# A change to a kernel

A Trainium2 kernel in raw Bass. Each change is traced through the code before it is run; then its result is given, and at the end why.

## The inputs

From the reference program:

~~~python
D_MODEL = 1024
BATCH = 1
SEQ = 128
DEPTH = 1
DEC_BATCH = 1
DEC_SEQ = 512
PAST_LEN = 256
GRID_W = 64
NA_HEADS = 8
HEAD_DIM = 64
NA_WIDTH = NA_HEADS * HEAD_DIM
WIN_ROWS = 8
WIN_COLS = 16
POOL_WINDOWS = (2, 4, 8, 16)
N_POOL_GROUPS = 4
POOL_GROUP_DIM = 128
POOL_WIDTH = N_POOL_GROUPS * POOL_GROUP_DIM
POOL_OUT_DIM = D_MODEL // N_POOL_GROUPS
N_EXPERTS = 16
CAPACITY_FACTOR = 2
D_EXPERT = 2752
N_MOD = 6
Q_BLOCK = 128
IN_WIDTH = 3 * NA_WIDTH + POOL_WIDTH + 2 * D_MODEL
EPS = 1e-6
NEG_INF = -1e30
kernel_name = "hybrid_na_pool_ecmoe_diffusion_step"
_drawn_inputs = setup_inputs
def setup_inputs(seed: int = 0) -> dict:
    key = jax.random.key(seed)
    ks = jax.random.split(key, 24)
    def nrm(k, shape, s):
        return jax.random.normal(k, shape, jnp.float32) * s
    return {
        'x_prompt': nrm(ks[0], (BATCH, SEQ, D_MODEL), 1.0),
        'x_sample': nrm(ks[1], (DEC_BATCH, DEC_SEQ, D_MODEL), 1.0),
        'cache_k': nrm(ks[2], (DEC_BATCH, DEPTH, PAST_LEN, NA_HEADS, HEAD_DIM), 1.0),
        'cache_v': nrm(ks[3], (DEC_BATCH, DEPTH, PAST_LEN, NA_HEADS, HEAD_DIM), 1.0),
        'c': nrm(ks[4], (DEC_BATCH, D_MODEL), 1.0),
        'c_ctx': nrm(ks[5], (D_MODEL,), 1.0),
        'norm1_g': 1.0 + nrm(ks[6], (DEPTH, D_MODEL), 0.02),
        'norm2_g': 1.0 + nrm(ks[7], (DEPTH, D_MODEL), 0.02),
        'w_ada': nrm(ks[8], (DEPTH, D_MODEL, N_MOD * D_MODEL), 0.5 * D_MODEL ** -0.5),
        'b_ada': nrm(ks[9], (DEPTH, N_MOD * D_MODEL), 0.02),
        'w_in': nrm(ks[10], (DEPTH, D_MODEL, IN_WIDTH), D_MODEL ** -0.5),
        'q_norm_g': 1.0 + nrm(ks[11], (DEPTH, HEAD_DIM), 0.02),
        'k_norm_g': 1.0 + nrm(ks[12], (DEPTH, HEAD_DIM), 0.02),
        'rpb': nrm(ks[13], (DEPTH, NA_HEADS, 2 * WIN_ROWS - 1, 2 * WIN_COLS - 1), 0.1),
        'w_att_proj': nrm(ks[14], (DEPTH, NA_WIDTH, D_MODEL), NA_WIDTH ** -0.5),
        'w_pool': nrm(ks[15], (DEPTH, N_POOL_GROUPS, POOL_GROUP_DIM, POOL_OUT_DIM), POOL_GROUP_DIM ** -0.5),
        'pool_scale': 1.0 + nrm(ks[16], (DEPTH, D_MODEL), 0.02),
        'w_out': nrm(ks[17], (DEPTH, D_MODEL, D_MODEL), D_MODEL ** -0.5),
        'w_router': nrm(ks[18], (DEPTH, D_MODEL, N_EXPERTS), D_MODEL ** -0.5),
        'w_gate_e': nrm(ks[19], (DEPTH, N_EXPERTS, D_MODEL, D_EXPERT), D_MODEL ** -0.5),
        'w_up_e': nrm(ks[20], (DEPTH, N_EXPERTS, D_MODEL, D_EXPERT), D_MODEL ** -0.5),
        'w_down_e': nrm(ks[21], (DEPTH, N_EXPERTS, D_EXPERT, D_MODEL), D_EXPERT ** -0.5),
    }
def setup_inputs(seed=0):
    import zlib
    import numpy as np
    out = dict(_drawn_inputs(seed))
    spreads = {}
    factors = {'cache_k': 5.817,
     'cache_v': 4.794,
     'norm1_g': 2.865,
     'norm2_g': 8.0,
     'q_norm_g': 8.0,
     'k_norm_g': 3.116,
     'rpb': 200.0,
     'pool_scale': 8.0}
    for name, (base, spread) in spreads.items():
        noise = np.random.default_rng([zlib.crc32(name.encode()), seed]).standard_normal(out[name].shape)
        drawn = base * np.exp(spread * noise) if base else spread * noise
        out[name] = __import__('jax').numpy.asarray(drawn.astype(out[name].dtype))
    for name, factor in factors.items():
        out[name] = (out[name] * factor).astype(out[name].dtype)
    return out
~~~

## The kernel

This version passes the check below. Parts that the changes do not touch are left out, as marked.

~~~python
from contextlib import ExitStack
import numpy as np
import concourse.bass as bass
from concourse import mybir
D = 1024
KD = D // 128
LAT, CTX = 512, 128
TOK = LAT + CTX
NT = TOK // 128
GRID_W, GRID_R = 64, 8
H, DH = 8, 64
PAST = 256
NE = 16
F = 2752
CAP_L, CAP_C = 2 * LAT // NE, 2 * CTX // NE
SLOTS = CAP_L + CAP_C
FC = 512
NCH = -(-F // FC)
NFB = -(-F // 128)
RING = 6
SLOT = KD * 512
PIECE = SLOT // 2
WBUF = 3
STREAM = 3
EPS = 1e-6
UNITS = 4 * H
WINDOW_BASE = (0, 8, 24, 32)
BIAS_VARIANT = (0, 1, 1, 2)
POOL_HALO = 8
ADA1 = [("ada", n) for n in range(4)]
QKV = [("in", 1), ("in", 0), ("in", 2)]
GATES = [("in", n) for n in range(3, 8)]
ADA2 = [("ada", n) for n in range(4, 12)]
TAIL = [("att", 0), ("out", 0), ("out", 1)]
CHUNKS = ADA1 + QKV + GATES + ADA2 + TAIL
C_QKV, C_GATES, C_ADA2, C_TAIL = 4, 7, 12, 20
SLOT_OF = (0, 1, 2, 0) + (1, 0, 1) + (0, 1, 0, 1, 0) + (1, 0, 2, 1, 0, 2, 1, 0) + (2, 1, 0)
TILES = (NT - 1,) + tuple(range(NT - 1))
GATE1_END = C_QKV + 2
USES = [SLOT_OF.count(s) for s in range(RING)]
assert len(SLOT_OF) == len(CHUNKS)
def start(c):
    return 0 if c == 0 else F - (NCH - c) * FC
def width(c):
    return start(c + 1) - start(c) if c + 1 < NCH else FC
def fblocks(c):
    w = width(c)
    n = 128 if w % 128 == 0 else w // 2
    return [(f, n) for f in range(0, w, n)]
ORDER = [("gate", 0), ("up", 0)]
# ... lines 51 to 53 left out
PIECES = []
# ... lines 55 to 62 left out
NP = len(PIECES)
assert NP % WBUF == 0 and len(ORDER) % RING == 0
FIRST = {p[1:3]: min(i for i, q in enumerate(PIECES) if q[1:3] == p[1:3]) for p in PIECES}
LAST = {p[1:3]: max(i for i, q in enumerate(PIECES) if q[1:3] == p[1:3]) for p in PIECES}
SCALE_AT = 1
SCATTER_AT = 4
def step_kernel(nc, a, out):
    f32, f32r, u32 = mybir.dt.float32, mybir.dt.float32r, mybir.dt.uint32
    ALU = mybir.AluOpType
    ACT = mybir.ActivationFunctionType
    AX = mybir.AxisListType.X
    ds = bass.ds
    w_ada = a["w_ada"][0].rearrange("(k p) n -> p k n", p=128)
# ... lines 76 to 84 left out
    NR = H * 15 * 31
    with ExitStack() as ctx:
        top = [-(-nc.sbuf_base // 64) * 64]
        def place(name, offset, shape, dt=f32):
            return nc.alloc_sbuf_tensor_at(name, shape, dt, offset=offset)
        def sb(name, shape, dt=f32):
            n = 4 * int(np.prod(shape[1:]))
            top[0] += -(-n // 32) * 32
            return place(name, top[0] - -(-n // 32) * 32, shape, dt)
        def sem(name):
            return ctx.enter_context(nc.semaphore(name))
        rpb_pad = nc.dram_tensor("rpb_pad", [1, NR + 32], f32, kind="Internal").ap()
        xn_rows = nc.dram_tensor("xn_rows", [TOK, D], f32, kind="Internal").ap()
        x = sb("x", [128, NT, D])
        keep = sb("keep", [128, 128])
        vecT = sb("vecT", [128, 90])
        modT = sb("modT", [128, 48, 2])
        scale1 = sb("scale1", [128, 8, 2])
        scale2 = sb("scale2", [128, 8, 2])
        small = sb("small", [128, 160])
# ... lines 105 to 111 left out
        mixer = place("mixer", shared, [128, RING * SLOT + 2 * WBUF * PIECE])
# ... lines 113 to 115 left out
        misc = place("misc", behind, [128, 4640])
        hT_all = place("hT_all", behind + 4 * 4640, [128, KD, TOK])
# ... lines 118 to 132 left out
        gate2_row = sb("gate2_row", [SLOTS, D])
        assert max(top[0], end_of_mixer) <= nc.sbuf_usable_end
        slots = [ring[:, s * SLOT:(s + 1) * SLOT] for s in range(RING)]
        stream = [mixer[:, s * SLOT:(s + 1) * SLOT] for s in range(STREAM)]
        xe_f = y_f[:, 0:KD * SLOTS].rearrange("p (k s) -> p k s", s=SLOTS)
        def at(buf, start, *shape):
            n = 1
            for s in shape:
                n *= s
            v = buf[:, start:start + n]
            if len(shape) == 2:
                return v.rearrange("p (a b) -> p a b", b=shape[1])
            if len(shape) == 3:
                return v.rearrange("p (a b c) -> p a b c", b=shape[1], c=shape[2])
            return v
        ident = keep[:, 0:128]
# ... lines 149 to 184 left out
        mod_row = at(misc, 2048, 2, 512)
        q_apart = misc[:, 2048:4096].rearrange("p (b o h n) -> p b o h n", b=2, o=2, h=4)
        probsT = [at(misc, 1024, 512), at(misc, 1536, 512)]
        diag = at(misc, 3072, 4, 128)
        diag2 = [at(misc, 2048, 4, 128), at(misc, 2560, 4, 128)]
        gated = at(misc, 0, D)
        h2T = at(misc, 1024, KD, 128)
        square_junk = at(misc, 2048, D)
        mask = at(misc, 4096, 3, 32)
        pool_fix = at(misc, 4192, 4, 2, 8)
        ones = at(misc, 4256, 128)
        slot_sets = at(misc, 4384, 2, SLOTS)
        condT = at(misc, 4544, 2, KD)
        sigT = at(misc, 4560, 2 * KD)
        gT = at(misc, 4576, 1, 2)
        kg_row = at(mixer, 36352, DH)
        w_router = at(hT_all.rearrange("p k t -> p (k t)"), 0, KD, NE)
        xn2 = [at(hT_all.rearrange("p k t -> p (k t)"), 1024 * (1 + i), D) for i in range(2)]
        aff = at(hT_all.rearrange("p k t -> p (k t)"), 3072, NT, NE)
        affN = misc[0:NE, 0:TOK]
# ... lines 205 to 218 left out
        ps = ctx.enter_context(nc.psum_tensor("ps", [128, 8, 512], f32))
# ... lines 220 to 224 left out
        slot_loaded = [sem(f"slot_loaded{s}") for s in range(RING)]
# ... lines 226 to 229 left out
        cond_sig, cond_ready = sem("cond_sig"), sem("cond_ready")
        mod_done, mod_copied, mod_turned = sem("mod_done"), sem("mod_copied"), sem("mod_turned")
        mod_ready, q_spread = sem("mod_ready"), sem("q_spread")
        diag2_ready, row2_done = sem("diag2_ready"), sem("row2_done")
        past_turned, past_ready = sem("past_turned"), sem("past_ready")
        proj_done, qk_squared, qk_ms, qk_root = sem("proj_done"), sem("qk_squared"), sem("qk_ms"), sem("qk_root")
        qk_normed, qk_turned, qkT_ready = sem("qk_normed"), sem("qk_turned"), sem("qkT_ready")
# ... lines 237 to 247 left out
        branches_done, merged = sem("branches_done"), sem("merged")
        merged_high, merged_cut = sem("merged_high"), sem("merged_cut")
        out_high, out_cut = sem("out_high"), sem("out_cut")
        out_done, x2_ready, squared2, ms2_ready, root2 = (sem("out_done"), sem("x2_ready"), sem("squared2"),
                                                          sem("ms2_ready"), sem("root2"))
        xn2_ready, xn2_turned, h2_ready, logits_done = (sem("xn2_ready"), sem("xn2_turned"), sem("h2_ready"),
                                                        sem("logits_done"))
        max2_ready, exp2_ready, aff_ready, aff_turned = (sem("max2_ready"), sem("exp2_ready"), sem("aff_ready"),
                                                         sem("aff_turned"))
        best_ready, best_turned = sem("best_ready"), sem("best_turned")
        router_loaded = sem("router_loaded")
        rows_saved = [sem("rows_saved0"), sem("rows_saved1")]
        gate2_ready, iota_loaded = sem("gate2_ready"), sem("iota_loaded")
        dve_step, pool_step = sem("dve_step"), sem("pool_step")
# ... lines 262 to 270 left out
        def chunk_read(i):
            if i < C_QKV:
                return mod_done, i + 1
            if i < C_GATES:
                return proj_done, NT * (i - C_QKV + 1)
            if i < C_ADA2:
                return gate_done, 4 * (i - C_GATES + 1)
            if i < C_TAIL:
                return mod_done, C_QKV + i - C_ADA2 + 1
            return (branches_done, KD) if i == C_TAIL else (out_done, 2 * NT)
        def chunk_slot(i):
            return stream[SLOT_OF[i]].rearrange("p (k n) -> p k n", n=512)
        def chunk_there(i):
            return slot_loaded[SLOT_OF[i]], 16 * SLOT_OF[:i + 1].count(SLOT_OF[i])
        def expert_dst(j):
            kind, c = ORDER[j]
            n = D if kind == "down" else width(c)
            blocks = len(fblocks(c)) if kind == "down" else KD
            return slots[j % RING][:, 0:blocks * n].rearrange("p (b n) -> p b n", n=n)
        def load_expert(eng, e, j, free_at=None):
            kind, c = ORDER[j]
            dst = expert_dst(j)
            if free_at is not None:
                eng.wait_ge(lo_ready, free_at)
                eng.sem_inc(slots_refilled, 1)
            if kind == "down":
                n = fblocks(c)[0][1]
                dst = dst[0:n]
                src = w_down[ds(e, 1), start(c):start(c) + width(c), :].rearrange("e (b p) n -> (e p) b n", p=n)
            else:
                w = w_gate if kind == "gate" else w_up
                src = w[ds(e, 1), :, :, start(c):start(c) + width(c)].rearrange("e p k f -> (e p) k f")
            eng.dma_start(dst, src).then_inc(slot_loaded[j % RING], 16)
        def arrived(e, j):
            return e * (16 * (len(ORDER) // RING)) + 16 * (USES[j % RING] + j // RING + 1)
        def piece_shape(p):
            j, kind, c, b0, nb = PIECES[p]
            return (fblocks(c)[0][1], nb * D) if kind == "down" else (128, nb * width(c))
        def piece(p):
            j, kind, c, b0, nb = PIECES[p]
            return expert_dst(j)[0:piece_shape(p)[0], b0:b0 + nb, :].rearrange("p b n -> p (b n)")
        def pieces_before(j):
            return len([p for p in PIECES if p[0] < j])
        @block.sync
        def _(sp):
            def load_x(t):
                src = xs[t] if t < 4 else a["x_prompt"][0]
                sp.dma_start(x[:, t, :], src).then_inc(x_loaded[t], 16)
            sp.dma_start(rows[KD:2 * KD, :], a["c_ctx"].rearrange("(k p) -> k p", p=128)).then_inc(cond_loaded, 16)
            load_x(0)
            for i, (kind, n) in enumerate(CHUNKS):
                s = SLOT_OF[i]
                if i == C_ADA2 + 2:
                    sp.wait_ge(*chunk_read(C_ADA2 - 1))
                elif s in SLOT_OF[:i]:
                    last = max(j for j in range(i) if SLOT_OF[j] == s)
                    sp.wait_ge(*chunk_read(last))
                if kind == "att":
                    sp.dma_start(stream[s].rearrange("p (k n) -> p k n", n=D), w_att).then_inc(slot_loaded[s], 16)
                else:
                    w = {"ada": w_ada, "in": w_in, "out": w_out}[kind]
                    sp.dma_start(chunk_slot(i), w[:, :, n * 512:(n + 1) * 512]).then_inc(slot_loaded[s], 16)
                if i < 2:
                    load_x(2 * i + 1)
# ... lines 335 to 340 left out
                if i == C_QKV + 1:
                    sp.wait_ge(pad_written, 48)
                    for r in range(GRID_R):
                        for h in range(H):
                            src = bass.AP(rpb_pad.tensor, (h * 15 + 7 - r) * 31, [[1, 16], [31, GRID_R], [1, 48]])
                            sp.dma_start(rpb_wide[r:128:GRID_R, h], src).then_inc(wide_loaded, 16)
                if i == C_ADA2 + 2:
                    sp.dma_start(w_pool, a["w_pool"][0].rearrange("g p n -> p g n")).then_inc(pool_loaded, 16)
            sp.wait_ge(gate_done, 20)
            sp.dma_start(w_router, a["w_router"][0].rearrange("(k p) n -> p k n", p=128)).then_inc(router_loaded, 16)
            sp.wait_ge(branches_done, KD)
            load_expert(sp, 0, 2)
            sp.wait_ge(out_done, 2 * NT)
            for j in (0, 1, 3, 4, 5):
                load_expert(sp, 0, j)
            sp.wait_ge(best_ready, 1)
            sp.wait_ge(rows_saved[0], 16 * 3)
            sp.wait_ge(rows_saved[1], 16 * 2)
            sp.dma_start(iota[:, :], a["const_iota"]).then_inc(iota_loaded, 16)
            J = len(ORDER)
            with sp.Fori(0, NE - 1) as e:
# ... lines 362 to 366 left out
            for t in range(NT):
                sp.wait_ge(added, 1 + NE * 2 * NT + 2 * (t + 1))
                sp.dma_start(ys[t] if t < 4 else out["y_prompt"][0], x[:, t, :]).then_inc(stored, 16)
            sp.wait_ge(stored, 16 * (NT + 1))
            sp.wait_ge(kstate_stored, 16)
        @block.tensor
        def _(pe):
            mm, tr = nc.tensor.matmul, nc.tensor.transpose
            def chunk_arrived(i):
                pe.wait_ge(*chunk_there(i))
            def product(m, bank):
                i = m if m < C_QKV else C_ADA2 + m - C_QKV
                chunk_arrived(i)
                for k in range(KD):
                    last = mm(ps[0:2, bank, :], condT[:, :, k], chunk_slot(i)[:, k, :],
                              start=(k == 0), stop=(k == KD - 1))
                last.then_inc(mod_done, 1)
            def turn_modulation(m, bank, o):
                pe.wait_ge(mod_copied, m + 1)
                for b in range(4):
                    last = tr(ps[:, bank, o + 2 * b:o + 2 * b + 2], mod_row[0:2, m % 2, b * 128:(b + 1) * 128],
                              ident[0:2, 0:2])
                last.then_inc(mod_turned, 1)
            def turn_x(t):
                pe.wait_ge(x_normed, t + 1)
                if t >= 3:
                    pe.wait_ge(h_copied, t - 2)
                for k in range(KD):
                    last = tr(ps[:, 2 * (t % 3) + k // 4, k % 4 * 128:(k % 4 + 1) * 128],
                              xn[t % 2][:, k * 128:(k + 1) * 128], ident)
                last.then_inc(x_turned, 1)
            pe.wait_ge(cond_loaded, 48)
            tr(ps[:, 7, 0:2 * KD], rows[0:2 * KD], ident[0:2 * KD, 0:2 * KD]).then_inc(cond_turned, 1)
            pe.wait_ge(cond_ready, 1)
            product(0, 6)
# ... lines 402 to 464 left out
            NU = UNITS + 2
# ... lines 466 to 538 left out
                last.then_inc(gate_done, 1)
            pe.wait_ge(gate_copied, 38)
            pe.wait_ge(attT_ready, 5)
            for m in range(C_QKV, C_QKV + len(ADA2)):
                product(m, (2, 5)[m % 2])
                if m > C_QKV:
                    turn_modulation(m - 1, 6 if m - 1 >= GATE1_END else 0, 8 * (m - 1))
                i = m - GATE1_END - 1
                if 0 <= i < 4:
                    pe.wait_ge(diag_ready, i + 1)
                    if i:
                        pe.wait_ge(row_copied, i)
                    mm(ps[:, 7, :], ones, diag, start=True, stop=True).then_inc(row_done, 1)
            turn_modulation(m, 6, 8 * m)
            chunk_arrived(C_TAIL)
            pe.wait_ge(pool_loaded, 16)
            pe.wait_ge(pooled_ready, 2 * 4)
            pe.wait_ge(gate_copied, 40)
            wa = stream[SLOT_OF[C_TAIL]].rearrange("p (k n) -> p k n", n=D)
            for n in range(KD):
                if n == 1:
                    pe.wait_ge(mod_ready, 1)
                    pe.wait_ge(row_copied, 4)
                if n >= 2:
# ... lines 563 to 574 left out
            def router(m):
                pe.wait_ge(h2_ready, m + 1)
                for k in range(KD):
                    last = mm(ps[:, 6, m * NE:(m + 1) * NE], h2T[:, k, :], w_router[:, k, :],
                              start=(k == 0), stop=(k == KD - 1))
                last.then_inc(logits_done, 1)
            def turn_normed(m):
                if m:
                    pe.wait_ge(h2_ready, m)
                pe.wait_ge(xn2_ready, m + 1)
                for k in range(KD):
                    last = tr(ps[:, 4 + k // 4, k % 4 * 128:(k % 4 + 1) * 128],
                              xn2[m % 2][:, k * 128:(k + 1) * 128], ident)
                last.then_inc(xn2_turned, 1)
            for t in range(NT):
                if t >= 2:
                    pe.wait_ge(x2_ready, t - 1)
                for half in range(2):
                    for k in range(KD):
                        if t == 0:
                            pe.wait_ge(merged_cut, k + 1)
                            pe.wait_ge(out_cut, half * KD + k + 1)
                        for n, (h, w) in enumerate(((merged_hi, out_hi), (merged_lo, out_hi), (merged_hi, out_lo))):
                            last = mm(ps[:, t % 2 * 2 + half, :], h[:, k, t * 128:(t + 1) * 128], w[half][:, k, :],
                                      start=(k == 0 and n == 0), stop=(k == KD - 1 and n == 2))
                    last.then_inc(out_done, 1)
                    if half == 0 and t:
                        turn_normed(t - 1)
# ... lines 603 to 608 left out
                last = tr(ps[0:NE, 7 if t < 4 else 4, t % 4 * 128:(t % 4 + 1) * 128], aff[:, t, :], ident)
            last.then_inc(aff_turned, 1)
            pe.wait_ge(x2_ready, NT)
            for i in range(4):
                pe.wait_ge(diag2_ready, i + 1)
                mm(ps[0:SLOTS, i // 2, :], slot_sets[:, i % 2, :], diag2[i % 2], start=(i % 2 == 0), stop=(i % 2 == 1)
                   ).then_inc(row2_done, 1)
            pe.wait_ge(best_ready, 1)
            tr(ps[0:SLOTS, 5, 0:NE], best, ident[0:NE, 0:NE])
            tr(ps[0:SLOTS, 5, NE:2 * NE], best_place, ident[0:NE, 0:NE]).then_inc(best_turned, 1)
            def turn_gathered(e):
                pe.wait_ge(gathered, 16 * (e + 1))
                for d in range(KD):
                    last = tr(ps[:, d // 4 * 2, d % 4 * SLOTS:(d % 4 + 1) * SLOTS], x_rows[:, d * 128:(d + 1) * 128],
                              ident[0:SLOTS, 0:SLOTS])
                last.then_inc(xe_turned, 1)
            def turn_hidden(e, c):
                pe.wait_ge(h_done, e * NCH + c + 1)
                for b, (f, n) in enumerate(fblocks(c)):
                    last = tr(ps[0:n, 6, b * SLOTS:(b + 1) * SLOTS], hid[:, c % 2, f:f + n], ident[0:SLOTS, 0:SLOTS])
                last.then_inc(h_turned, 1)
            def scatter(e, i, bank=7, banks=1):
                if i >= banks or banks == 1:
                    pe.wait_ge(added, e * 2 * NT + i + 2 - banks)
                t, half = divmod(i, 2)
                for n, y in enumerate((y_hi, y_lo)):
                    last = mm(ps[:, bank, :], back[:, t * 128:(t + 1) * 128], y[:, half * 512:(half + 1) * 512],
                              start=(n == 0), stop=(n == 1))
                last.then_inc(scattered, 1)
# ... lines 638 to 692 left out
        def _(act):
            A = nc.scalar.activation
            def load_rows(name, r, loaded):
                src = a[name][0]
                act.dma_start(rows[r:r + src.shape[0] // 128, :], src.rearrange("(k p) -> k p", p=128)
                              ).then_inc(loaded, 16)
# ... lines 699 to 710 left out
            def copy_modulation(m, bank):
                act.wait_ge(mod_done, m + 1)
                A(mod_row[0:2, m % 2, :], ps[0:2, bank, :], ACT.Copy).then_inc(mod_copied, 1)
            def copy_h(t):
                act.wait_ge(x_turned, t + 1)
                b = 2 * (t % 3)
                A(hT[:, :, t * 128:(t + 1) * 128].rearrange("p (a k) n -> p a k n", a=2),
                  ps[:, b:b + 2, :].rearrange("p a (k n) -> p a k n", n=128), ACT.Copy).then_inc(h_copied, 1)
# ... lines 719 to 739 left out
            def in_high_part(c, k):
                if k == 0:
                    act.wait_ge(*chunk_there(C_QKV + c))
                A(in_hi[k], chunk_slot(C_QKV + c)[:, k, :], ACT.Copy).then_inc(in_high, 1)
# ... lines 744 to 747 left out
            def turned_out(m):
                act.wait_ge(qk_turned, m + 1)
                t = TILES[m % NT]
                dst = (kT, qT)[m // NT][:, :, t * 128:(t + 1) * 128]
                A(dst, ps[:, 4 + m % 2, :].rearrange("p (k n) -> p k n", n=128), ACT.Copy,
                  scale=gT[:, 0, 1 - m // NT:2 - m // NT]).then_inc(qkT_ready, 1)
# ... lines 754 to 774 left out
            NU = UNITS + 2
            def block_high_part(i):
                c = C_GATES + i // 4
                if i % 4 == 0:
                    act.wait_ge(*chunk_there(c))
                A(block_hi[i % 2], chunk_slot(c)[:, :, i % 4 * 128:(i % 4 + 1) * 128], ACT.Copy).then_inc(block_high, 1)
            for u in range(NU + 1):
# ... lines 782 to 794 left out
                if u >= 1:
                    m = u - 1
                    act.wait_ge(probs_turned, m + 1)
                    if m >= 2:
                        act.wait_ge(pv_done, m - 1)
                    A(probsT[m % 2], ps[:, 3 + m % 2, :], ACT.Copy).then_inc(probsT_ready, 1)
            block_high_part(0)
            act.wait_ge(pv_done, NU)
# ... lines 803 to 805 left out
            for i in range(20):
# ... lines 807 to 810 left out
                if i < 4:
                    A(u_lat[:, i, POOL_HALO:POOL_HALO + LAT].rearrange("p (r c) -> p r c", c=GRID_W),
                      lat.rearrange("p (c r) -> p r c", r=GRID_R), ACT.Copy).then_inc(gate_copied, 1)
                    A(u_ctx[:, i, POOL_HALO:POOL_HALO + CTX], con, ACT.Copy).then_inc(gate_copied, 1)
                else:
                    g = (gaT if i < 12 else gbT)[:, (i - 4) % KD, :]
                    A(g[:, 0:LAT], lat, ACT.Sigmoid).then_inc(gate_copied, 1)
                    A(g[:, LAT:TOK], con, ACT.Sigmoid).then_inc(gate_copied, 1)
            for m in range(C_QKV, C_QKV + len(ADA2)):
                copy_modulation(m, (2, 5)[m % 2])
                i = m - GATE1_END - 1
                if 0 <= i < 4:
                    act.wait_ge(row_done, i + 1)
                    A(gate1_row[:, i // 2, i % 2 * 512:(i % 2 + 1) * 512], ps[:, 7, :], ACT.Copy).then_inc(row_copied, 1)
            def out_high_part(half):
                c = C_TAIL + 1 + half
                act.wait_ge(*chunk_there(c))
                for k in range(KD):
                    A(out_hi[half][:, k, :], chunk_slot(c)[:, k, :], ACT.Copy).then_inc(out_high, 1)
            act.wait_ge(pooled_ready, 8)
            out_high_part(0)
            for n in range(KD):
                act.wait_ge(merged, n + 1)
                A(merged_hi[:, n, :], gaT[:, n, :], ACT.Copy).then_inc(merged_high, 1)
            act.wait_ge(branches_done, KD)
            out_high_part(1)
            for t in range(NT + 1):
# ... lines 838 to 846 left out
                if t < NT:
                    act.wait_ge(x2_ready, t + 1)
                    A(square_junk, x[:, t, :], ACT.Square, accum_out=ss2[:, t:t + 1]).then_inc(squared2, 1)
                    act.wait_ge(ms2_ready, t + 1)
                    A(rs2[:, t:t + 1], ss2[:, t:t + 1], ACT.Sqrt).then_inc(root2, 1)
# ... lines 852 to 854 left out
            act.wait_ge(max2_ready, 1)
            A(aff, aff, ACT.Exp).then_inc(exp2_ready, 1)
            for half in range(2):
                act.wait_ge(row2_done, 2 * half + 2)
                A(gate2_row[:, half * 512:(half + 1) * 512], ps[0:SLOTS, half, :], ACT.Copy).then_inc(gate2_ready, 1)
            def high_columns(e):
                act.wait_ge(xe_mod, e + 1)
                A(xe_hi[:, :, :], xe_f, ACT.Copy).then_inc(xe_high, 1)
            def silu(e, c):
                act.wait_ge(pieces_used, WBUF + e * NP + LAST["gate", c] + 1)
                if c < 2:
                    act.wait_ge(h_turned, e * NCH + NCH)
                else:
                    act.wait_ge(h_turned, e * NCH + NCH + c - 1)
                A(hid[:, c % 2, 0:width(c)], ps[0:SLOTS, c % 2, 0:width(c)], ACT.Silu).then_inc(silu_ready, 1)
            def high_hidden(e, c):
                act.wait_ge(h_turned, e * NCH + NCH + c + 1)
                kb, nb = fblocks(c)[0][1], len(fblocks(c))
                A(hT_hi[0:kb, c % 2, 0:nb, :], ps[0:kb, 6, 0:nb * SLOTS].rearrange("p (b s) -> p b s", s=SLOTS),
                  ACT.Copy).then_inc(h_high, 1)
            def high_rows(e):
                act.wait_ge(y_scaled, e + 1)
                act.wait_ge(scattered, 2 * NT * (e + 1))
                A(y_hi[:, :], y_f[0:SLOTS, :], ACT.Copy).then_inc(y_high, 1)
            high_columns(0)
            with act.Fori(0, NE) as e:
# ... lines 881 to 898 left out
        def _(dve):
            V = nc.vector
            steps = [0]
            def then(ins):
                steps[0] += 1
                ins.then_inc(dve_step, 1)
                dve.wait_ge(dve_step, steps[0])
# ... lines 906 to 938 left out
            def in_low_parts(c):
                dve.wait_ge(proj_done, NT * c + 1)
                for k in range(KD):
                    dve.wait_ge(in_high, c * KD + k + 1)
                    V.tensor_tensor(stream_r[SLOT_OF[C_QKV + c]][:, k, :], chunk_slot(C_QKV + c)[:, k, :],
                                    in_hi[k].bitcast(f32), ALU.subtract).then_inc(in_cut, 1)
# ... lines 945 to 963 left out
            NU = UNITS + 2
            dve.wait_ge(bias_ready, 3)
            def finish_tile(j):
                dve.wait_ge(pv_done, min(H * (j + 1), NU))
                sums = expsum[:, j * H:(j + 1) * H]
                then(V.reciprocal(inv_sum, sums))
                if j == 0:
                    dve.wait_ge(kstate_stored, 16)
                if j >= 2:
                    dve.wait_ge(att_turned, j - 1)
                V.tensor_tensor(att[j % 2].rearrange("p (h d) -> p h d", d=DH),
                                ps[:, 5 + j % 2, :].rearrange("p (h d) -> p h d", d=DH),
                                inv_sum.unsqueeze(2).broadcast_to([128, H, DH]), ALU.mult).then_inc(att_scaled, 1)
            def copy_turned(j):
                dve.wait_ge(att_turned, j + 1)
                V.tensor_copy(attT[:, :, j * 128:(j + 1) * 128],
                              ps[:, 7, :].rearrange("p (k n) -> p k n", n=128)).then_inc(attT_ready, 1)
            def block_low_part(i):
                dve.wait_ge(block_high, i + 1)
                V.tensor_tensor(block_lo[i % 2], chunk_slot(C_GATES + i // 4)[:, :, i % 4 * 128:(i % 4 + 1) * 128],
                                block_hi[i % 2].bitcast(f32), ALU.subtract).then_inc(block_cut, 1)
# ... lines 985 to 1007 left out
            for g in range(4):
                block_low_part(g + 2)
                dve.wait_ge(gate_copied, 2 * (g + 1))
                for u_set, L, order in ((u_lat, LAT, True), (u_ctx, CTX, False)):
# ... lines 1012 to 1027 left out
                    else:
                        dst, fi, ui = pooledT[:, g, LAT:TOK], f[:, c:c + L], u[:, c:c + L]
                    V.scalar_tensor_tensor(dst, fi, 1.0 / (2 << g), ui, ALU.mult, ALU.subtract).then_inc(pooled_ready, 1)
                    dve.wait_ge(pooled_ready, 2 * g + (1 if order else 2))
            for i in range(6, 20):
# ... lines 1033 to 1036 left out
            for i in range(4):
# ... lines 1038 to 1040 left out
                V.tensor_tensor(diag, ident.unsqueeze(1).broadcast_to([128, 4, 128]),
                                cols.broadcast_to([128, 4, 128]), ALU.mult).then_inc(diag_ready, 1)
            dve.wait_ge(mod_turned, C_QKV + len(ADA2))
            then(V.tensor_tensor(modT[:, 24:48, :], ps[:, 6, 48:96].rearrange("p (n c) -> p n c", c=2),
                                 b_ada[:, 24:48].unsqueeze(2).broadcast_to([128, 24, 2]), ALU.add))
            V.scalar_tensor_tensor(scale2[:, :, :], modT[:, 32:40, :], 1.0,
                                   vecT[:, 24:32].unsqueeze(2).broadcast_to([128, 8, 2]), ALU.add, ALU.mult
                                   ).then_inc(mod_ready, 1)
            def merged_low_part(n):
                dve.wait_ge(merged_high, n + 1)
                V.tensor_tensor(merged_lo[:, n, :], gaT[:, n, :], merged_hi[:, n, :].bitcast(f32), ALU.subtract
                                ).then_inc(merged_cut, 1)
            def out_low_part(half, k):
                dve.wait_ge(out_high, half * KD + k + 1)
                V.tensor_tensor(out_lo[half][:, k, :], chunk_slot(C_TAIL + 1 + half)[:, k, :],
                                out_hi[half][:, k, :].bitcast(f32), ALU.subtract).then_inc(out_cut, 1)
            for n in range(KD):
                dve.wait_ge(branches_done, n + 1)
                b = n % 2 * 4
                for o, m, w in ((0, LAT, 0), (LAT, CTX, 1)):
# ... lines 1061 to 1132 left out
            def fit_columns(e):
                dve.wait_ge(xe_turned, e + 1)
                X = ps[:, 0:3:2, 0:4 * SLOTS].rearrange("p a (k s) -> p a k s", s=SLOTS)
# ... lines 1136 to 1146 left out
            def hidden(e, c):
                dve.wait_ge(pieces_used, WBUF + e * NP + LAST["up", c] + 1)
                dve.wait_ge(silu_ready, e * NCH + c + 1)
                h = hid[:, c % 2, 0:width(c)]
                V.tensor_tensor(h, h, ps[0:SLOTS, 2 + c % 2, 0:width(c)], ALU.mult).then_inc(h_done, 1)
            def low_hidden(e, c):
                dve.wait_ge(h_high, e * NCH + c + 1)
                kb, nb = fblocks(c)[0][1], len(fblocks(c))
                V.tensor_tensor(hT_lo[0:kb, c % 2, 0:nb, :],
                                ps[0:kb, 6, 0:nb * SLOTS].rearrange("p (b s) -> p b s", s=SLOTS),
                                hT_hi[0:kb, c % 2, 0:nb, :].bitcast(f32), ALU.subtract).then_inc(hT_ready, 1)
            def scale_rows(e):
                dve.wait_ge(pieces_used, WBUF + e * NP)
                dve.wait_ge(xe_ready, e + 1)
                V.scalar_tensor_tensor(y_f[0:SLOTS, :].rearrange("p (a n) -> p a n", a=2), ps[0:SLOTS, 4:6, :],
                                       gates[:, ds(e, 1)], gate2_row[:, :].rearrange("p (a n) -> p a n", a=2),
                                       ALU.mult, ALU.mult).then_inc(y_scaled, 1)
            def add_back(e, i, bank=7):
                dve.wait_ge(scattered, 2 * NT + e * 2 * NT + i + 1)
                t, half = divmod(i, 2)
                xt = x[:, t, half * 512:(half + 1) * 512]
                V.tensor_tensor(xt, xt, ps[:, bank, :], ALU.add).then_inc(added, 1)
# ... lines 1169 to 1202 left out
        def _(pool):
# ... lines 1204 to 1211 left out
            G = nc.gpsimd
            pool.wait_ge(qkT_ready, 2 * NT)
            pool.wait_ge(bias_ready, 3)
            G.memset(q_apart[DH:128, :, 0], 0.0).then_inc(pool_step, 1)
            pool.wait_ge(pool_step, 1)
            G.memset(q_apart[0:DH, :, 1], 0.0).then_inc(pool_step, 1)
            for j in range(NT):
                pool.wait_ge(pool_step, 2 + j)
                if j >= 2:
                    pool.wait_ge(scores_done, H * (j - 1))
                t = slice(j * 128, (j + 1) * 128)
                G.tensor_copy(q_apart[0:DH, j % 2, 0], qT[0:DH, :, t]).then_inc(pool_step, 1)
                pool.wait_ge(pool_step, 3 + j)
                G.tensor_copy(q_apart[DH:128, j % 2, 1], qT[DH:128, :, t]).then_inc(q_spread, 1)
                pool.wait_ge(q_spread, j + 1)
            pool.wait_ge(mod_ready, 1)
            pool.wait_ge(squared2, NT)
            for i in range(4):
                if i >= 2:
                    pool.wait_ge(row2_done, i - 1)
                cols = modT[:, 40 + i // 2 * 4:44 + i // 2 * 4, i % 2:i % 2 + 1]
                G.tensor_tensor(diag2[i % 2], ident.unsqueeze(1).broadcast_to([128, 4, 128]),
                                cols.broadcast_to([128, 4, 128]), ALU.mult).then_inc(diag2_ready, 1)
            pool.wait_ge(rows_saved[0], 16 * 3)
            pool.wait_ge(rows_saved[1], 16 * 2)
            def gather(e):
                pool.wait_ge(place_ready, e + 1)
                pool.sem_inc(gathers_begun, 1)
                nc.gpsimd.indirect_dma_start(
                    out=x_rows[:, :], out_offset=None, in_=xn_rows,
                    in_offset=bass.IndirectOffsetOnAxis(ap=place_now[:, 0:1], axis=0)).then_inc(gathered, 16)
            def low_columns(e):
                pool.wait_ge(xe_high, e + 1)
                G.tensor_tensor(xe_lo[:, :, :], xe_f, xe_hi[:, :, :].bitcast(f32), ALU.subtract).then_inc(xe_ready, 1)
            def low_rows(e):
                pool.wait_ge(y_high, e + 1)
                G.tensor_tensor(y_lo[:, :], y_f[0:SLOTS, :], y_hi[:, :].bitcast(f32), ALU.subtract
                                ).then_inc(y_ready, 1)
            gather(0)
            with pool.Fori(0, NE) as e:
                pool.wait_ge(xe_turned, e + 1)
                gather(e + 1)
                low_columns(e)
                low_rows(e)
            low_columns(NE)
def _constants():
    keep = np.eye(128, dtype=np.float32)
    mixer = np.zeros((128, 448), np.float32)
# ... lines 1260 to 1269 left out
            fix[g, 1, i] = w / (min(i - 8 + w - w // 2, 0) - (i - 8 - w // 2))
    mixer[:, 96:160] = fix.reshape(1, 64)
    mixer[:, 160:288] = 1.0
    mixer[:, 288:288 + CAP_L] = 1.0
    mixer[:, 288 + SLOTS + CAP_L:288 + 2 * SLOTS] = 1.0
    iota = np.tile(np.arange(TOK, dtype=np.float32), (SLOTS, 1))
    return {"const_keep": keep, "const_mixer": mixer, "const_iota": iota}
_OUTS = {"y_prompt": (1, CTX, D), "y_sample": (1, LAT, D), "state_k": (CTX, H * DH), "state_v": (CTX, H * DH)}
def kernel(**inputs):
# ... lines 1279 to 1283 left out
    for name, v in {**inputs, **_constants()}.items():
        v = np.ascontiguousarray(v)
        arrays[f"in_{name}"] = v
        a[name] = nc.dram_tensor(f"in_{name}", v.shape, mybir.dt.from_np(v.dtype), kind="ExternalInput").ap()
    for name, shape in _OUTS.items():
        out[name] = nc.dram_tensor(f"out_{name}", shape, mybir.dt.float32, kind="ExternalOutput").ap()
# ... lines 1290 to 1294 left out
~~~

## The check

Each version is built for the chip and then run in the instruction-level simulator with its race detector on. The run must end, and the outputs must be finite and agree with the reference within bounds. A version can fail by a data race, a semaphore race, a deadlock, NaN or inf, wrong values, a read of memory that it has not written, or a refusal by the build. The simulator fills memory that was never written with NaN and refuses most reads of bytes that still belong to an earlier tile.

## Change 1, to the kernel above

~~~diff
--- before.py
+++ after.py
@@ -30,11 +30,12 @@
 ADA1 = [("ada", n) for n in range(4)]
 QKV = [("in", 1), ("in", 0), ("in", 2)]
 GATES = [("in", n) for n in range(3, 8)]
-ADA2 = [("ada", n) for n in range(4, 12)]
+ADA2 = [("ada", n) for n in range(4, 10)]
 TAIL = [("att", 0), ("out", 0), ("out", 1)]
-CHUNKS = ADA1 + QKV + GATES + ADA2 + TAIL
-C_QKV, C_GATES, C_ADA2, C_TAIL = 4, 7, 12, 20
-SLOT_OF = (0, 1, 2, 0) + (1, 0, 1) + (0, 1, 0, 1, 0) + (1, 0, 2, 1, 0, 2, 1, 0) + (2, 1, 0)
+ADA3 = [("ada", n) for n in range(10, 12)]
+CHUNKS = ADA1 + QKV + GATES + ADA2 + TAIL + ADA3
+C_QKV, C_GATES, C_ADA2, C_TAIL, C_ADA3 = 4, 7, 12, 18, 21
+SLOT_OF = (0, 1, 2, 0) + (1, 0, 1) + (0, 1, 0, 1, 0) + (1, 0, 2, 1, 0, 1) + (2, 1, 0) + (2, 5)
 TILES = (NT - 1,) + tuple(range(NT - 1))
 GATE1_END = C_QKV + 2
 USES = [SLOT_OF.count(s) for s in range(RING)]
@@ -98,7 +99,7 @@
         x = sb("x", [128, NT, D])
         keep = sb("keep", [128, 128])
         vecT = sb("vecT", [128, 90])
-        modT = sb("modT", [128, 48, 2])
+        modT = sb("modT", [128, 40, 2])
         scale1 = sb("scale1", [128, 8, 2])
         scale2 = sb("scale2", [128, 8, 2])
         small = sb("small", [128, 160])
@@ -186,19 +187,19 @@
         q_apart = misc[:, 2048:4096].rearrange("p (b o h n) -> p b o h n", b=2, o=2, h=4)
         probsT = [at(misc, 1024, 512), at(misc, 1536, 512)]
         diag = at(misc, 3072, 4, 128)
-        diag2 = [at(misc, 2048, 4, 128), at(misc, 2560, 4, 128)]
         gated = at(misc, 0, D)
         h2T = at(misc, 1024, KD, 128)
         square_junk = at(misc, 2048, D)
         mask = at(misc, 4096, 3, 32)
         pool_fix = at(misc, 4192, 4, 2, 8)
         ones = at(misc, 4256, 128)
-        slot_sets = at(misc, 4384, 2, SLOTS)
+        slot_sets = misc[0:2, 4384:4384 + SLOTS]
         condT = at(misc, 4544, 2, KD)
         sigT = at(misc, 4560, 2 * KD)
         gT = at(misc, 4576, 1, 2)
         kg_row = at(mixer, 36352, DH)
-        w_router = at(hT_all.rearrange("p k t -> p (k t)"), 0, KD, NE)
+        w_router = at(hT_all.rearrange("p k t -> p (k t)"), 4224, KD, NE)
+        b_gate2 = hT_all.rearrange("p k t -> p (k t)")[0:2, 0:D]
         xn2 = [at(hT_all.rearrange("p k t -> p (k t)"), 1024 * (1 + i), D) for i in range(2)]
         aff = at(hT_all.rearrange("p k t -> p (k t)"), 3072, NT, NE)
         affN = misc[0:NE, 0:TOK]
@@ -230,7 +231,7 @@
         cond_sig, cond_ready = sem("cond_sig"), sem("cond_ready")
         mod_done, mod_copied, mod_turned = sem("mod_done"), sem("mod_copied"), sem("mod_turned")
         mod_ready, q_spread = sem("mod_ready"), sem("q_spread")
-        diag2_ready, row2_done = sem("diag2_ready"), sem("row2_done")
+        row2_done = sem("row2_done")
         past_turned, past_ready = sem("past_turned"), sem("past_ready")
         proj_done, qk_squared, qk_ms, qk_root = sem("proj_done"), sem("qk_squared"), sem("qk_ms"), sem("qk_root")
         qk_normed, qk_turned, qkT_ready = sem("qk_normed"), sem("qk_turned"), sem("qkT_ready")
@@ -255,7 +256,7 @@
         max2_ready, exp2_ready, aff_ready, aff_turned = (sem("max2_ready"), sem("exp2_ready"), sem("aff_ready"),
                                                          sem("aff_turned"))
         best_ready, best_turned = sem("best_ready"), sem("best_turned")
-        router_loaded = sem("router_loaded")
+        router_loaded, bias2_loaded = sem("router_loaded"), sem("bias2_loaded")
         rows_saved = [sem("rows_saved0"), sem("rows_saved1")]
         gate2_ready, iota_loaded = sem("gate2_ready"), sem("iota_loaded")
         dve_step, pool_step = sem("dve_step"), sem("pool_step")
@@ -277,9 +278,11 @@
                 return gate_done, 4 * (i - C_GATES + 1)
             if i < C_TAIL:
                 return mod_done, C_QKV + i - C_ADA2 + 1
-            return (branches_done, KD) if i == C_TAIL else (out_done, 2 * NT)
+            if i < C_ADA3:
+                return (branches_done, KD) if i == C_TAIL else (out_done, 2 * NT)
+            return mod_done, C_QKV + len(ADA2) + i - C_ADA3 + 1
         def chunk_slot(i):
-            return stream[SLOT_OF[i]].rearrange("p (k n) -> p k n", n=512)
+            return at(mixer, SLOT_OF[i] * SLOT, KD, 512)
         def chunk_there(i):
             return slot_loaded[SLOT_OF[i]], 16 * SLOT_OF[:i + 1].count(SLOT_OF[i])
         def expert_dst(j):
@@ -318,7 +321,7 @@
                 sp.dma_start(x[:, t, :], src).then_inc(x_loaded[t], 16)
             sp.dma_start(rows[KD:2 * KD, :], a["c_ctx"].rearrange("(k p) -> k p", p=128)).then_inc(cond_loaded, 16)
             load_x(0)
-            for i, (kind, n) in enumerate(CHUNKS):
+            for i, (kind, n) in enumerate(CHUNKS[:C_ADA3]):
                 s = SLOT_OF[i]
                 if i == C_ADA2 + 2:
                     sp.wait_ge(*chunk_read(C_ADA2 - 1))
@@ -348,11 +351,16 @@
                     sp.dma_start(w_pool, a["w_pool"][0].rearrange("g p n -> p g n")).then_inc(pool_loaded, 16)
             sp.wait_ge(gate_done, 20)
             sp.dma_start(w_router, a["w_router"][0].rearrange("(k p) n -> p k n", p=128)).then_inc(router_loaded, 16)
-            sp.wait_ge(branches_done, KD)
-            load_expert(sp, 0, 2)
-            sp.wait_ge(out_done, 2 * NT)
-            for j in (0, 1, 3, 4, 5):
+            sp.dma_start(b_gate2, a["b_ada"][:, 5 * D:6 * D].broadcast_to([2, D])).then_inc(bias2_loaded, 16)
+            for i in range(C_ADA3, C_ADA3 + 2):
+                sp.wait_ge(*((branches_done, KD) if i == C_ADA3 else (out_done, 2 * NT)))
+                sp.dma_start(chunk_slot(i), w_ada[:, :, CHUNKS[i][1] * 512:(CHUNKS[i][1] + 1) * 512]
+                             ).then_inc(slot_loaded[SLOT_OF[i]], 16)
+            for j in (0, 1, 3, 4):
                 load_expert(sp, 0, j)
+            for i in range(C_ADA3, C_ADA3 + 2):
+                sp.wait_ge(*chunk_read(i))
+                load_expert(sp, 0, SLOT_OF[i])
             sp.wait_ge(best_ready, 1)
             sp.wait_ge(rows_saved[0], 16 * 3)
             sp.wait_ge(rows_saved[1], 16 * 2)
@@ -374,12 +382,14 @@
             mm, tr = nc.tensor.matmul, nc.tensor.transpose
             def chunk_arrived(i):
                 pe.wait_ge(*chunk_there(i))
-            def product(m, bank):
-                i = m if m < C_QKV else C_ADA2 + m - C_QKV
+            def product(m, bank, bias_row=None):
+                i = [i for i, (kind, n) in enumerate(CHUNKS) if kind == "ada"][m]
                 chunk_arrived(i)
+                if bias_row is not None:
+                    mm(ps[0:2, bank, :], ident[0:2, 0:2], bias_row, start=True, stop=False)
                 for k in range(KD):
                     last = mm(ps[0:2, bank, :], condT[:, :, k], chunk_slot(i)[:, k, :],
-                              start=(k == 0), stop=(k == KD - 1))
+                              start=(k == 0 and bias_row is None), stop=(k == KD - 1))
                 last.then_inc(mod_done, 1)
             def turn_modulation(m, bank, o):
                 pe.wait_ge(mod_copied, m + 1)
@@ -539,8 +549,9 @@
                 last.then_inc(gate_done, 1)
             pe.wait_ge(gate_copied, 38)
             pe.wait_ge(attT_ready, 5)
-            for m in range(C_QKV, C_QKV + len(ADA2)):
-                product(m, (2, 5)[m % 2])
+            for m in range(C_QKV, C_QKV + len(ADA2) + 1):
+                if m < C_QKV + len(ADA2):
+                    product(m, (2, 5)[m % 2])
                 if m > C_QKV:
                     turn_modulation(m - 1, 6 if m - 1 >= GATE1_END else 0, 8 * (m - 1))
                 i = m - GATE1_END - 1
@@ -549,7 +560,6 @@
                     if i:
                         pe.wait_ge(row_copied, i)
                     mm(ps[:, 7, :], ones, diag, start=True, stop=True).then_inc(row_done, 1)
-            turn_modulation(m, 6, 8 * m)
             chunk_arrived(C_TAIL)
             pe.wait_ge(pool_loaded, 16)
             pe.wait_ge(pooled_ready, 2 * 4)
@@ -609,9 +619,14 @@
                 last = tr(ps[0:NE, 7 if t < 4 else 4, t % 4 * 128:(t % 4 + 1) * 128], aff[:, t, :], ident)
             last.then_inc(aff_turned, 1)
             pe.wait_ge(x2_ready, NT)
-            for i in range(4):
-                pe.wait_ge(diag2_ready, i + 1)
-                mm(ps[0:SLOTS, i // 2, :], slot_sets[:, i % 2, :], diag2[i % 2], start=(i % 2 == 0), stop=(i % 2 == 1)
+            pe.wait_ge(squared2, NT)
+            pe.wait_ge(bias2_loaded, 16)
+            for half in range(2):
+                product(C_QKV + len(ADA2) + half, half, b_gate2[:, half * 512:(half + 1) * 512])
+            for half in range(2):
+                m = C_QKV + len(ADA2) + half
+                pe.wait_ge(mod_copied, m + 1)
+                mm(ps[0:SLOTS, 2 + half, :], slot_sets, mod_row[0:2, m % 2, :], start=True, stop=True
                    ).then_inc(row2_done, 1)
             pe.wait_ge(best_ready, 1)
             tr(ps[0:SLOTS, 5, 0:NE], best, ident[0:NE, 0:NE])
@@ -816,8 +831,9 @@
                     g = (gaT if i < 12 else gbT)[:, (i - 4) % KD, :]
                     A(g[:, 0:LAT], lat, ACT.Sigmoid).then_inc(gate_copied, 1)
                     A(g[:, LAT:TOK], con, ACT.Sigmoid).then_inc(gate_copied, 1)
-            for m in range(C_QKV, C_QKV + len(ADA2)):
-                copy_modulation(m, (2, 5)[m % 2])
+            for m in range(C_QKV, C_QKV + len(ADA2) + 1):
+                if m < C_QKV + len(ADA2):
+                    copy_modulation(m, (2, 5)[m % 2])
                 i = m - GATE1_END - 1
                 if 0 <= i < 4:
                     act.wait_ge(row_done, i + 1)
@@ -855,8 +871,10 @@
             act.wait_ge(max2_ready, 1)
             A(aff, aff, ACT.Exp).then_inc(exp2_ready, 1)
             for half in range(2):
-                act.wait_ge(row2_done, 2 * half + 2)
-                A(gate2_row[:, half * 512:(half + 1) * 512], ps[0:SLOTS, half, :], ACT.Copy).then_inc(gate2_ready, 1)
+                copy_modulation(C_QKV + len(ADA2) + half, half)
+            for half in range(2):
+                act.wait_ge(row2_done, half + 1)
+                A(gate2_row[:, half * 512:(half + 1) * 512], ps[0:SLOTS, 2 + half, :], ACT.Copy).then_inc(gate2_ready, 1)
             def high_columns(e):
                 act.wait_ge(xe_mod, e + 1)
                 A(xe_hi[:, :, :], xe_f, ACT.Copy).then_inc(xe_high, 1)
@@ -1041,8 +1059,8 @@
                 V.tensor_tensor(diag, ident.unsqueeze(1).broadcast_to([128, 4, 128]),
                                 cols.broadcast_to([128, 4, 128]), ALU.mult).then_inc(diag_ready, 1)
             dve.wait_ge(mod_turned, C_QKV + len(ADA2))
-            then(V.tensor_tensor(modT[:, 24:48, :], ps[:, 6, 48:96].rearrange("p (n c) -> p n c", c=2),
-                                 b_ada[:, 24:48].unsqueeze(2).broadcast_to([128, 24, 2]), ALU.add))
+            then(V.tensor_tensor(modT[:, 24:40, :], ps[:, 6, 48:80].rearrange("p (n c) -> p n c", c=2),
+                                 b_ada[:, 24:40].unsqueeze(2).broadcast_to([128, 16, 2]), ALU.add))
             V.scalar_tensor_tensor(scale2[:, :, :], modT[:, 32:40, :], 1.0,
                                    vecT[:, 24:32].unsqueeze(2).broadcast_to([128, 8, 2]), ALU.add, ALU.mult
                                    ).then_inc(mod_ready, 1)
@@ -1224,14 +1242,6 @@
                 pool.wait_ge(pool_step, 3 + j)
                 G.tensor_copy(q_apart[DH:128, j % 2, 1], qT[DH:128, :, t]).then_inc(q_spread, 1)
                 pool.wait_ge(q_spread, j + 1)
-            pool.wait_ge(mod_ready, 1)
-            pool.wait_ge(squared2, NT)
-            for i in range(4):
-                if i >= 2:
-                    pool.wait_ge(row2_done, i - 1)
-                cols = modT[:, 40 + i // 2 * 4:44 + i // 2 * 4, i % 2:i % 2 + 1]
-                G.tensor_tensor(diag2[i % 2], ident.unsqueeze(1).broadcast_to([128, 4, 128]),
-                                cols.broadcast_to([128, 4, 128]), ALU.mult).then_inc(diag2_ready, 1)
             pool.wait_ge(rows_saved[0], 16 * 3)
             pool.wait_ge(rows_saved[1], 16 * 2)
             def gather(e):
@@ -1270,8 +1280,8 @@
             fix[g, 1, i] = w / (min(i - 8 + w - w // 2, 0) - (i - 8 - w // 2))
     mixer[:, 96:160] = fix.reshape(1, 64)
     mixer[:, 160:288] = 1.0
-    mixer[:, 288:288 + CAP_L] = 1.0
-    mixer[:, 288 + SLOTS + CAP_L:288 + 2 * SLOTS] = 1.0
+    mixer[0, 288:288 + CAP_L] = 1.0
+    mixer[1, 288 + CAP_L:288 + SLOTS] = 1.0
     iota = np.tile(np.arange(TOK, dtype=np.float32), (SLOTS, 1))
     return {"const_keep": keep, "const_mixer": mixer, "const_iota": iota}
 _OUTS = {"y_prompt": (1, CTX, D), "y_sample": (1, LAT, D), "state_k": (CTX, H * DH), "state_v": (CTX, H * DH)}
~~~

### Trace

1. Hunks in order.
- Chunk tables: ADA2 falls to 6, ADA3 holds ada 10 and 11, C_TAIL=18, C_ADA3=21, new SLOT_OF.
- `modT` goes from 48 to 40 columns.
- `diag2` goes. `slot_sets` becomes misc[0:2, 4384:4464]. `w_router` moves to hT_all 4224..4352. `b_gate2` is hT_all[0:2, 0:1024].
- Semaphores: `diag2_ready` removed, `bias2_loaded` added.
- `chunk_read` gains an ADA3 case; `chunk_slot` now uses `at(mixer, ...)`.
- SP: the loop stops at 21, then loads the bias and two chunks into slots 2 and 5, then the expert chunks.
- PE: `product` takes a bias row; the ADA2 loop has one extra trip; the row2 matmuls use banks 0..3.
- ACT: matching loop, two more `copy_modulation`, gate2 copies from banks 2 and 3.
- DVE: modT add is 16 wide. Pool: diag2 block and the two waits ahead of it removed.
- Constants: two one-hot rows.

2. Do the tables agree? Chunks: 4+3+5+6+3+2=23; SLOT_OF has 23 entries. Slot 2 holds chunks 2, 14, 18, 21, so USES[2]=4; slot 5 holds 22, so USES[5]=1. `product` finds ada indices 0..3, 12..17, 21, 22. m=9 gives 17, m=10 gives 21, m=11 gives 22. The tables close.

3. Slot reuse in the main SP loop. Chunk 14 (slot 2) waits on chunk 11's gate. Chunk 17 (slot 1) waits on chunk 15: mod_done 4+3+1=8. Att, chunk 18 (slot 2), waits on 14: mod_done 7. Out 0, chunk 19 (slot 1), waits on 17: mod_done 10. Out 1, chunk 20 (slot 0), waits on 16: mod_done 9. Each value names the product that read the slot, and a PE increment sits on the last matmul, so the reads are complete.

4. ADA3 loads. Chunk 21 overwrites att's slot after `branches_done, KD`, att's last read. Chunk 22 goes to slot 5 (columns 20480..24576) after `out_done, 2*NT`, the point at which expert chunk 5 was loaded before. `chunk_slot` for slot 5 must not index `stream` (three entries); `at(mixer, SLOT_OF[i] * SLOT, KD, 512)` answers that. Could the earlier expert loads have covered less than a slot? ORDER's later entries are left out; att itself filled all of slot 2.

5. Expert loads after them. `chunk_read(21)` is mod_done 4+6+0+1=11, and for 22 it is 12. Then `load_expert(sp, 0, 2)` and `(sp, 0, 5)`. `arrived(0,2)` is 16*(4+0+1)=80, after chunk 21's 64; `arrived(0,5)` is 32, after 16. PE has waited for 64 and 16 before mod_done 11 and 12, so no two DMAs in flight share a slot semaphore.

6. Can this deadlock? PE reaches the late products after aff_turned. Chunk 22 needs only out_done, earlier on PE. PE then waits mod_copied 11; ACT gets there after max2_ready and Exp, both upstream of aff_turned. SP holds chunks 2 and 5 until mod_done 11 and 12. A wait for expert chunk 2 or 5 on PE ahead of the late products, or on ACT or DVE ahead of aff_ready, would close a cycle; ACT's printed lines up to the Exp have none. Some of the DVE lines there are left out.

7. The ADA2 loops. PE m=4..9 make products and m=10 has none; m=10 does `turn_modulation(9, 6, 72)`, columns 72..79. Row work: i=m-7, so m=7..10 gives i=0..3, all four gate1 parts. At m=10 PE waits diag_ready 4 and row_copied 3; ACT's trip at m=9 gave row_copied 3. mod_turned reaches 10, which DVE awaits; it reads bank 6 columns 48..79, 16 pairs, into modT 24..39. `scale2` reads 32..39. Removed columns 40..47 were read by the deleted Pool block among printed lines.

8. Is mod_row safe late? It is misc 2048..3071, shared with `square_junk`. `pe.wait_ge(squared2, NT)` precedes product 10, and ACT's copy waits mod_done 11, so the squares are complete before it. Parity: m=10 uses row 0, m=11 row 1. The last earlier readers, turn 8 and turn 9, precede on PE. Old diag2 filled the same columns over the same window, up to before best_turned.

9. condT (misc 4544..4559) is now read late. Does anything overwrite it? Printed misc views: gated, h2T, square_junk, affN stay below 3072, q_apart and diag below 4096; the constants end at 4544. Views in the gaps are left out. No printed writer touches it through a printed misc view.

10. The new operands. `b_gate2`: bias [1,1024] broadcast to [2,1024], columns 5120..6143, matching ada chunks 10 and 11. The DMA follows gate_done 20, the last hT read; PE waits bias2_loaded 16. It is clear of xn2 (1024..3071), aff (3072..3151) and w_router (4224..4351). If iota should alias it, SP's mod_done 12 wait already orders that load after the reads.

11. The accumulation group. The bias matmul has K=2, M=2, start=True; the eight k matmuls have start=False and stop on the last. The Trainium skill's PSUM page says the first clears the bank's bits on the quadrant and later ones add. Each bank holds one group. The value is cond·w+b in both rows.

12. The row2 product: slot_sets [2,80] as stationary, mod_row [2,512] moving, output [80,512]. Row 0 is one at slots 0..63, row 1 at 64..79; cond 1 is c_ctx (`rows[KD:2*KD]`). This matches the old pairing. The const columns 288..368 still land at 4384..4464, and nothing past them is read.

13. Bank conflicts? Banks 0..3 held output products; `x2_ready, NT` ends DVE's reads. ACT copies bank 0 while PE may write bank 1 or 2: distinct banks. PE writes bank 2 only after mod_copied 11. Then `turn_gathered(0)` writes banks 0 and 2. Formerly it had to follow ACT's bank 0 read, signalled by gate2_ready 1; that count now marks the bank 2 read, and bank 0's copy precedes it on ACT. The awaiting line is left out, yet either count 1 or 2 covers both banks.

14. The two removed Pool waits ahead of the diag2 loop: mod_ready and squared2. Pool next waits rows_saved and then place_ready, the latter downstream of best_turned on PE, which has waited for both. No printed wait still names `diag2_ready`; printed row2_done waits are 1 and 2.

15. Forecast: no fault is found in printed lines. The riskiest access is ACT's late write of mod_row over `square_junk`, closed by `pe.wait_ge(squared2, NT)`. The residue is unseen aliases of condT and hT_all 4224. A pass is expected.

Verdict before the run: it passes the check (chance of passing: 83 in 100).

### Result

The version passed the check.

## Why change 1 passed

A near version deadlocked:

~~~text
DeadlockException: Deadlock detected!
simulate(): machine quiescent with 59 timeline(s) still parked — deadlock:
  core 0 I-208: parked on SemWait { wait: SyncWait { sync_type: semaphore, id: 174, ant_name: Some("branches_done"), wait_mode: sem_ge_imm, wait_value: Some(8), wait_reg: None }, receive_overhead_ns: 0 }
  core 0 I-2306: parked on SemWait { wait: SyncWait { sync_type: semaphore, id: 173, ant_name: Some("row_copied"), wait_mode: sem_ge_imm, wait_value: Some(4), wait_reg: None }, receive_overhead_ns: 29 }
[cut]
~~~

From that version to this one:

~~~diff
--- before.py
+++ after.py
@@ -550,6 +550,7 @@
             pe.wait_ge(gate_copied, 38)
             pe.wait_ge(attT_ready, 5)
-            for m in range(C_QKV, C_QKV + len(ADA2)):
-                product(m, (2, 5)[m % 2])
+            for m in range(C_QKV, C_QKV + len(ADA2) + 1):
+                if m < C_QKV + len(ADA2):
+                    product(m, (2, 5)[m % 2])
                 if m > C_QKV:
                     turn_modulation(m - 1, 6 if m - 1 >= GATE1_END else 0, 8 * (m - 1))
@@ -560,5 +561,4 @@
                         pe.wait_ge(row_copied, i)
                     mm(ps[:, 7, :], ones, diag, start=True, stop=True).then_inc(row_done, 1)
-            turn_modulation(m, 6, 8 * m)
             chunk_arrived(C_TAIL)
             pe.wait_ge(pool_loaded, 16)
@@ -832,6 +832,7 @@
                     A(g[:, 0:LAT], lat, ACT.Sigmoid).then_inc(gate_copied, 1)
                     A(g[:, LAT:TOK], con, ACT.Sigmoid).then_inc(gate_copied, 1)
-            for m in range(C_QKV, C_QKV + len(ADA2)):
-                copy_modulation(m, (2, 5)[m % 2])
+            for m in range(C_QKV, C_QKV + len(ADA2) + 1):
+                if m < C_QKV + len(ADA2):
+                    copy_modulation(m, (2, 5)[m % 2])
                 i = m - GATE1_END - 1
                 if 0 <= i < 4:
~~~

The easiest break was the shortened `ADA2` loop, which also drives the gate1 rows through `i = m - GATE1_END - 1`. `GATE1_END` is 6, so the four values i=0..3 need m=7..10. With six `ADA2` products, the old range gives m=4..9 and i stops at 2.

The near version ran exactly that. It made three row matmuls and three row copies, so `row_copied` ended at 3. The message shows I-2306 parked on `row_copied` at 4, which matches PE's `pe.wait_ge(row_copied, 4)` in the branch loop, the only printed wait for that value. With PE stopped there, `branches_done` cannot reach 8, and I-208 parks on it, likely SP's wait. The message names semaphores and values, not engines.

The passing version runs `range(C_QKV, C_QKV + len(ADA2) + 1)` on both PE and ACT. The `if m < C_QKV + len(ADA2):` guard keeps the product and its copy at six. The trip m=10 turns product 9, makes row 3 on PE and copies it on ACT, so `row_copied` reaches 4. The trailing `turn_modulation(m, 6, 8 * m)` had to go: with m=10 it would wait for `mod_copied` 11, whose copy ACT issues only later (not run).

The deciding rule, a wait needs as many increments, comes from the code; the message confirms it.

On a chip. No chip run of this version is shown, and a pass in the simulator leaves that open.

The trace in hindsight. Step 7 decided it: it ran m=7..10 to i=0..3 and found all four gate1 rows, the count the near version missed. It did not say that the old range would stop at i=2, and step 15 named another access as riskiest.

Step 13 is false in "ACT copies bank 0 while PE may write bank 1 or 2": PE's bank 2 matmul waits `mod_copied` 11, which follows the bank 0 copy, so only bank 1 is possible. Its next sentence says as much. Step 1 is loose in "the row2 matmuls use banks 0..3": the two late products write banks 0 and 1, and the row2 matmuls write only banks 2 and 3, through `ps[0:SLOTS, 2 + half, :]`.

Steps 4, 6, 9, 10, 13 and 14 leaned on left-out lines. The pass settles, for the simulator, the open doubts about the DVE lines in step 6, aliases of `condT` and the 4224 columns, and the left-out `gate2_ready` wait.

To carry over. When a list that sets a loop's range is shortened, recount every other index derived from the same loop variable, on each engine running that loop, against the final value its semaphore is awaited at.
